# A change to a kernel

A Trainium2 kernel in raw Bass. Each change is traced through the code before it is run; then its result is given, and at the end why.

## The inputs

From the reference program:

~~~python
D_MODEL = 1024
BATCH = 1
SEQ = 512
DEPTH = 2
HEAD_DIM = 64
RET_HEADS = 4
DSA_HEADS = 4
DIL_HEADS = 8
RET_W = RET_HEADS * HEAD_DIM
DSA_W = DSA_HEADS * HEAD_DIM
DIL_W = DIL_HEADS * HEAD_DIM
D_MIX = RET_W + DSA_W + DIL_W
RET_CHUNK = 128
RET_ROPE_BASE = 10000.0
KV_LATENT = 128
IDX_HEADS = 8
IDX_DIM = 64
TOPK_MAX = 256
QUERY_BLOCK = 128
DIL_PATTERNS = ((128, 1), (512, 4), (2048, 16))
D_FF = 4 * D_MODEL
NORM_EPS = 1e-6
RET_COLS = 4 * RET_W
DSA_SIZES = (DSA_W, KV_LATENT, IDX_HEADS * IDX_DIM, IDX_DIM, IDX_HEADS)
DSA_COLS = sum(DSA_SIZES)
DIL_COLS = 3 * DIL_W
N_IN = RET_COLS + DSA_COLS + DIL_COLS
CHUNK = 64
Q_BLOCK = 128
FOX_HEADS = 8
FOX_HEAD_DIM = 64
FOX_WIDTH = FOX_HEADS * FOX_HEAD_DIM
POOL_WINDOWS = (2, 4, 8, 16)
POOL_GROUPS = len(POOL_WINDOWS)
POOL_WIDTH = D_MODEL - FOX_WIDTH
POOL_GROUP_DIM = POOL_WIDTH // POOL_GROUPS
EVEN_IN_WIDTH = 3 * FOX_WIDTH + FOX_HEADS + POOL_WIDTH
LRU_WIDTH = D_MODEL
LRU_HEADS = 4
CONV_WIDTH = 4
def setup_inputs(seed=0):
    out = dict(first_inputs(seed))
    for name, value in second_inputs(seed + 1).items():
        if name != "x":
            out[name + "_2"] = value
    return out
def setup_inputs(seed=0):
    import zlib
    import numpy as np
    out = dict(_drawn_inputs(seed))
    spreads = {}
    factors = {'ret_norm_w': 5.451,
     'dsa_kv_norm_w': 8.0,
     'od_conv_b_2': 3.669,
     'od_b_a_2': 56.383,
     'od_b_x_2': 23.049}
    for name, (base, spread) in spreads.items():
        noise = np.random.default_rng([zlib.crc32(name.encode()), seed]).standard_normal(out[name].shape)
        drawn = base * np.exp(spread * noise) if base else spread * noise
        out[name] = jnp.asarray(drawn.astype(out[name].dtype))
    for name, factor in factors.items():
        out[name] = (out[name] * factor).astype(out[name].dtype)
    return out
~~~

## The kernel

This version passes the check below. Parts that the changes do not touch are left out, as marked.

~~~python
from contextlib import ExitStack
from itertools import chain
import numpy as np
import concourse.bass as bass
from concourse import mybir
F32 = mybir.dt.float32
F32R = mybir.dt.float32r
ALU = mybir.AluOpType
ACT = mybir.ActivationFunctionType
P = 128
S = 512
TB = S // P
D = 1024
DB = D // P
HD = 64
DEPTH = 2
DEPTH2 = 2
RET_H, DSA_H, DIL_H, FOX_H, IDX_H = 4, 4, 8, 8, 8
TOPK = min(256, S // 4)
D_FF = 4096
# ... lines 21 to 28 left out
C_DSAQ, C_CKV, C_QIDX, C_KIDX, C_WIDX = 1024, 1280, 1408, 1920, 1984
C_DIL = 1992
N_IN = 3528
KT = 4
RING = 2
BANKS = 8
HALF = 4
T_IDENT, T_ONES, T_MEAN, T_ROT, T_LOGC, T_CAUSAL, T_POOL = 0, 128, 256, 384, 512, 1024, 1536
# ... lines 37 to 39 left out
def shape_tables():
# ... lines 41 to 53 left out
    count = ((dist >= 0) & (dist <= 128)).astype(int)
    for dil, in ((4,), (16,)):
        count = count + ((dist >= 0) & (dist % dil == 0)).astype(int)
# ... lines 57 to 73 left out
class Signal:
    def __init__(self, sem):
        self.sem = sem
        self.n = 0
    def by(self, ins, k=1):
        ins.then_inc(self.sem, k)
        self.n += k
        return ins
def build(nc, a, out):
    ctx = ExitStack()
    with ctx:
        at = [16512]
        def place(name, shape, dt=F32, where=None):
            size = int(np.prod(shape[1:])) * 4
            off = where
            if where is None:
                off = at[0]
                at[0] += -(-size // 32) * 32
                assert at[0] <= 229368, (name, at[0])
            t = nc.alloc_sbuf_tensor_at(name, shape, dt, offset=off)
            t_off[name] = off
            return t
        t_off = {}
        x = place("x", [P, DB, S])
        h_hi, h_lo = place("h_hi", [P, DB, S], F32R), place("h_lo", [P, DB, S], F32R)
        hid_hi, hid_lo = place("hid_hi", [P, DB, S], F32R), place("hid_lo", [P, DB, S], F32R)
        raw = [place(f"raw{i}", [P, KT, 512]) for i in range(RING)]
# ... lines 101 to 107 stand in the diff
        ssum = place("ssum", [P, S])
        p_more = place("p_more", [P, S])
        pT_more = place("pT_more", [P, S])
        stat = place("stat", [P, 4 * P])
        region = at[0]
        ident = tab[:, T_IDENT:T_IDENT + P]
        ones = tab[:, T_ONES:T_ONES + P]
        mean_m = tab[:, T_MEAN:T_MEAN + P]
        rot_m = tab[:, T_ROT:T_ROT + P]
        p_t = [place(f"p{i}", [P, S], where=t_off[n]) for i, n in enumerate(("sq0", "sq1", "ssum", "p_more"))]
        pT = [place(f"pT{i}", [P, TB, P], where=t_off[n]) for i, n in enumerate(("tmp0", "tmp1", "pT_more"))]
        post_t = [tmp[0], tmp[1], pT_more]
        on = place("on", [P, 8, HD], where=t_off["rstd"])
        sx, sn, sd, sr = (stat[:, 0:64], stat[:, 64:128], stat[:, 128:192], stat[:, 192:256])
        xin = place("xin", [P, TB, D], where=t_off["hid_hi"])
        ps = ctx.enter_context(nc.psum_tensor("ps", [P, BANKS, 512], F32))
        names = (
            "loaded0 loaded1 hi_split lo_split slot_used bank_ready bank_free consts small "
            "sq_ready sq_used ln_done rstd_ready normed h_hi_done h_lo_done "
            "dve_link act_link relu_ready hid_hi_done hid_lo_done v_ready "
# ... lines 128 to 134 stand in the diff
        def fresh():
            for n in names:
                sg[n] = Signal(sems[n])
        class Slot:
            def __init__(self, pieces, rows):
# ... lines 140 to 149 stand in the diff
                for n in tiles:
                    pieces, c = [], 0
                    for (col, wid) in cols:
                        src = w[r0 + P * done:r0 + P * (done + n), col:col + wid]
# ... lines 154 to 162 stand in the diff
            def group_pairs(self, parts, tiles):
                first = len(self.slots)
                done = 0
                for n in tiles:
                    pieces, c = [], 0
                    for w, col, wid in parts:
# ... lines 169 to 176 stand in the diff
            def used(self, s):
                for g, (first, tiles) in enumerate(self.groups):
                    if first <= s < first + len(tiles):
                        if s == first + len(tiles) - 1:
                            return "bank_ready", HALF * (g + 1)
                        before = sum(len(t) - 1 for _, t in self.groups[:g])
                        return "slot_used", before + s - first + 1
        def load_slot(sp, s, pieces, wait):
            if wait is not None:
                sp.wait_ge(sems["lo_split"], wait)
            for src, c, wid in pieces:
# ... lines 188 to 194 stand in the diff
                           ACT.Copy).then_inc(sems["hi_split"], 1)
        def split_lo(pool, s, rows, width, count):
            pool.wait_ge(sems["hi_split"], count)
            pool.tensor_tensor(w_lo[s % RING][:, 0:rows, 0:width], raw[s % RING][:, 0:rows, 0:width],
                               w_hi[s % RING][:, 0:rows, 0:width].bitcast(F32),
                               ALU.subtract).then_inc(sems["lo_split"], 1)
        def stream_sp(sp, st):
            for s, slot in enumerate(st.slots):
                load_slot(sp, s, slot.pieces, s - RING + 1 if s >= RING else None)
        def stream_hi(act, st, s):
            if s < len(st.slots):
                slot = st.slots[s]
                split_hi(act, s, slot.rows, slot.width, st.landed[s], st.used(s - RING) if s >= RING else None)
# ... lines 208 to 211 left out
        def group_tiles(pe, g, s0, tiles, blocks, act_hi, act_lo, half, k0=0, ready=None, before=None):
            k_at = k0
            total = sum(tiles)
            nb = len({b[0] for b in blocks})
            freed = HALF * g if before is None else BANKS + HALF * before
            for i, nk in enumerate(tiles):
                s = s0 + i
                r = (i + s0_ring(s0)) % RING
                pe.wait_ge(sems["lo_split"], s + 1)
                last_slot = i == len(tiles) - 1
                def tile(m, k):
# ... lines 223 to 236 left out
                    for q, (lh, rh) in enumerate(pairs):
                        mm = pe.matmul(o, lh, rh, start=first and q == 0 and off == 0, stop=last and q == 2,
# ... lines 239 to 241 left out
                    if last_slot and m == len(blocks) - 1:
                        mm.then_inc(sems["bank_ready"], HALF - nb + 1)
                    elif last_slot and blocks[m + 1][0] != bank:
                        mm.then_inc(sems["bank_ready"], 1)
                    elif not last_slot and m == len(blocks) - 1:
                        mm.then_inc(sems["slot_used"], 1)
# ... lines 248 to 259 left out
        def group(*args, **kw):
            for _ in group_tiles(*args, **kw):
                pass
        class Pace:
            def __init__(self, tiles, first, steps):
                self.tiles, self.first, self.steps = tiles, first, steps
            def upto(self, i):
                return max(0, min(self.tiles, -(-self.tiles * (i - self.first + 1) // self.steps)))
            def step_of(self, t):
                return next(i for i in range(self.first - 1, 100) if self.upto(i) >= t)
            def emit(self, i, tiles):
                for _ in range(self.upto(i) - self.upto(i - 1)):
                    next(tiles, None)
# ... lines 273 to 277 left out
        def stats_act(act, src, n, scale, ready=None, between=()):
# ... lines 279 to 288 left out
            act.wait_ge(sems["ssq_done"], n + 1)
# ... lines 290 to 300 left out
        def stats_pe(pe, n, bank):
# ... lines 302 to 306 left out
            pe.matmul(ps[:, bank, :], ones, ssum[:], start=True, stop=True).then_inc(sems["ssq_done"], 1)
# ... lines 308 to 326 left out
        def norm_post(dve, src, gain, n, m, n_next=None, x0=0):
# ... lines 328 to 332 left out
                    sg["post"].by(dve.scalar_tensor_tensor(out=post_t[k % 3][:], in0=src(k), scalar=gain(k),
                                                           in1=rstd[:], op0=ALU.mult, op1=ALU.mult))
                if n_next is not None and k >= 2:
                    stats_add(dve, n_next, k - 2)
        def norm_post_pool(pool, m):
            for k in range(DB):
                pool.wait_ge(sems["post"], DB * m + k + 1)
# ... lines 340 to 346 left out
        class Attention:
            def __init__(self, heads, q, k, v, bias, mix0, u0, b0, decay=None):
                self.H, self.q, self.k, self.v, self.bias = heads, q, k, v, bias
                self.mix0, self.u0, self.b0, self.decay = mix0, u0, b0, decay
                self.units = [(qb, h) for qb in range(TB) for h in range(heads)]
            SB, PB, TS = 2, 4, 3
            TURN, VAL = 3, 5
            def scores(self, pe, i):
# ... lines 355 to 361 left out
                mm = pe.matmul(o, self.q[p0:p0 + HD, h // 2, qb * P:(qb + 1) * P],
                               self.k[p0:p0 + HD, h // 2, 0:n], start=True, stop=self.decay is None)
                if self.decay is not None:
                    sel, negc = self.decay
                    mm = pe.matmul(o, sel[:, h * P:(h + 1) * P], negc[:, 0:n], start=False, stop=True)
                mm.then_inc(sems["s_ready"], 1)
            def turn(self, pe, i):
# ... lines 369 to 375 left out
                for kb in range(qb + 1):
                    mm = pe.transpose(ps[:, 2, kb * P:(kb + 1) * P],
                                      p_t[i % self.PB][:, kb * P:(kb + 1) * P], ident)
                mm.then_inc(sems["pT_ready"], 1)
            def values(self, pe, i):
# ... lines 381 to 385 left out
                for kb in range(qb + 1):
                    mm = pe.matmul(ps[:, 3, h * HD:(h + 1) * HD], pT[i % self.TS][:, kb, :],
                                   self.v[:, kb, h * HD:(h + 1) * HD], start=kb == 0, stop=kb == qb,
                                   skip_group_check=True)
                mm.then_inc(sems["pv_done"], 1)
            def back(self, pe, qb, turned):
                pe.wait_ge(sems["o_norm"], self.b0 + qb + 1)
                pe.wait_ge(sems["pT_copied"], self.u0 + turned)
                for j in range(self.H // 2):
                    mm = pe.transpose(ps[:, 2, j * P:(j + 1) * P],
                                      on[:, 2 * j:2 * j + 2, :].rearrange("p a b -> p (a b)"), ident)
                mm.then_inc(sems["oT_ready"], 1)
# ... lines 398 to 484 left out
        def causal(qb):
            return tab[:, T_CAUSAL + S - P - qb * P:T_CAUSAL + S]
        def logc(qb):
            return tab[:, T_LOGC + S - P - qb * P:T_LOGC + S]
# ... lines 489 to 494 left out
        def gain_view(v):
            return v.rearrange("(k p) -> p k", p=P)
# ... lines 497 to 517 stand in the diff
                stats_bank[0] = 0
                stats_act(act, lambda k: x[:, k, :], 0, 1.0 / D, ready=("x_copied", 2))
            @block.vector
            def _(dve):
                dve.memset(one[:], 1.0)
                dve.memset(eps_c, EPS).then_inc(sems["x_copied"], 1)
                for k in range(DB):
                    dve.wait_ge(sems["x_T"], k + 1)
                    dve.tensor_copy(x[:, k, :], ps[:, k, :]).then_inc(sems["x_copied"], 1)
# ... lines 527 to 530 left out
        def first_layer(L):
# ... lines 532 to 539 left out
            widx = place("widx", [P, TB, IDX_H])
            top8 = place("top8", [P, 8])
            head_w = stat[0:IDX_H, :]
            q_idx = place("q_idx", [P, 4, S], where=t_off["hid_hi"] + 4 * 2048)
            retqk = place("retqk", [P, 4, S])
            retv = place("retv", [P, TB, 256], where=t_off["hid_hi"])
# ... lines 546 to 548 left out
            rl = p_t
            rtab = place("rtab", [P, T_RET], where=t_off["h_hi"])
            st_b = [place(f"ret_st{i}", [P, S], where=t_off["h_lo"] + i * 2048) for i in range(4)]
# ... lines 552 to 560 stand in the diff
            st.group(w_in, [(C_DIL + 1024, 512)], kv)
            st.group(w_in, [(C_DSAQ, 256), (C_RET + 768, 256)], kv)
            st.group(w_in, [(C_RET, 512)], kv)
            st.group(w_in, [(C_RET + 512, 256)], kv)
            G_MIX = len(st.groups)
            for r0 in (512, 0):
                st.group(a["w_out"][L], [(0, 512)], [KT], r0=r0)
                st.group(a["w_out"][L], [(512, 512)], [KT], r0=r0)
            beside_groups = range(2, G_MIX + 2)
# ... lines 570 to 573 left out
            G0, S0 = len(st.groups), len(st.slots)
            U0 = sum(len(t) - 1 for _, t in st.groups)
            CH = D_FF // D
            land0 = list(st.need)
            TOK = lambda n: [(t, 0, n, t, 0) for t in range(TB)]
            dil = Attention(DIL_H, dil_q, dil_k, dil_v, logc, 4, 0, 0)
            dsa = Attention(DSA_H, dsaq, dsa_k, dsa_v,
# ... lines 581 to 598 stand in the diff
                        load_slot(sp, s, st.slots[s].pieces, s - RING + 1)
                        if s == 2 * G_MIX + 1:
                            sp.wait_ge(sems["bank_ready"], HALF * G_MIX)
                            sp.dma_start(rtab[:], a["rtab"]).then_inc(sems["consts"], 16)
                    with sp.Fori(0, CH) as c:
                        for j in range(8):
                            col = 512 * (j % 4 // 2)
                            if j < 4:
                                src = a["w_up"][L, 512 * (j % 2):512 * (j % 2) + 512, bass.ds(D * c + col, 512)]
                            else:
# ... lines 609 to 614 stand in the diff
                    with pool.Fori(0, CH) as c:
                        for j in range(8):
                            split_lo(pool, j, KT, 512, 8 * c + S0 + j + 1)
                @block.tensor
                def _(pe):
# ... lines 620 to 634 left out
                    for t in range(TB):
                        mm = pe.transpose(ps[:, 2, t * IDX_H:(t + 1) * IDX_H], head_w[:, t * P:(t + 1) * P],
                                          ident[0:IDX_H, 0:IDX_H])
                    mm.then_inc(sems["head_w_T"], 1)
                    for i, (qb, h) in enumerate(units):
# ... lines 640 to 647 left out
                        pe.matmul(ps[:, i % 3, 0:(qb + 1) * P], q_idx[p0:p0 + HD, h // 2, qb * P:(qb + 1) * P],
                                  kk[p0:p0 + HD, 0:(qb + 1) * P], start=True, stop=True).then_inc(sems["idx_ready"], 1)
# ... lines 650 to 654 left out
                    pe.wait_ge(sems["consts"], 16 * 2)
# ... lines 656 to 667 left out
                    pe.wait_ge(sems["mix_lo"], TB)
                    pe.wait_ge(sems["bias_ready"], 3)
# ... lines 670 to 672 left out
                    def retention(i):
                        out_a.emit(i, tiles_a)
                        if i == ROT:
                            pe.wait_ge(sems["bank_free"], BANKS + HALF * (G_MIX + 1))
# ... lines 677 to 712 left out
                    pe.wait_ge(sems["mix_lo"], 2 * TB)
# ... lines 714 to 724 left out
                    pe.wait_ge(sems["bank_free"], BANKS + HALF * (G0 + 4 * CH - 1))
                    stats_pe(pe, 2, HALF * (G0 % 2))
                @block.scalar
                def _(act):
# ... lines 729 to 809 left out
                    with act.Fori(0, CH - 1) as c:
                        chunk(c, False)
                    chunk(CH - 1, True)
                    stats_act(act, lambda k: x[:, k, :], 2, 1.0 / D,
# ... lines 814 to 820 stand in the diff
                        sg["bank_free"].by(dve.tensor_copy(o, ps[:, HALF * half_of(g) + m, 0:width]))
                    dve.wait_ge(sems["bank_ready"], HALF)
# ... lines 823 to 825 left out
                    sg["head_w"].by(dve.tensor_scalar(head_w, ps[0:IDX_H, 2, :], IDX_H ** -0.5 * HD ** -0.5, None,
# ... lines 827 to 883 left out
                    for qb in range(1, TB):
                        sg["bias_ready"].by(dve.tensor_scalar(sc[qb][:], sc[qb][:], -2e38, NEG, ALU.is_gt, ALU.mult))
                    dve.wait_ge(sems["bias_ready"], 3)
                    dve.wait_ge(sems["mix_lo"], TB)
                    def add_out(g, m):
                        b = 4 * ((g - G_MIX) % 2) + m
                        dve.wait_ge(sems["bank_ready"], HALF * g + m + 1)
# ... lines 891 to 898 stand in the diff
                            for j in (2 * (i - ROT), 2 * (i - ROT) + 1):
                                dve.wait_ge(sems["ret_rot"], j + 1)
# ... lines 901 to 905 left out
                        for u in (2 * (i - RET), 2 * (i - RET) + 1):
                            if 0 <= u < RET_H * TB:
                                h, kb = divmod(u, TB)
# ... lines 909 to 914 left out
                        if i == GN - 1:
                            for j in range(2):
                                dve.wait_ge(sems["ret_o"], 2 * TB * (j + 1))
# ... lines 918 to 938 left out
                    dve.wait_ge(sems["bank_free"], BANKS + HALF * (G_MIX + 2))
# ... lines 940 to 969 left out
                    with dve.Fori(0, CH - 1) as c:
                        chunk(c, False)
                    chunk(CH - 1, True)
                    stats_add(dve, 2, DB - 1)
        with nc.Fori(0, DEPTH) as L:
            first_layer(L)
            clear()
        acc = None
        def second_layer(layer):
            fresh()
# ... lines 980 to 987 stand in the diff
                F = 512
                st.group(w_in, [(3 * F, P)], kv)
                st.group(w_in, [(0, 512)], kv)
                st.group(w_in, [(F, 512)], kv)
                st.group(w_in, [(2 * F, 512)], kv)
                st.group(w_in, [(3 * F + FOX_H, 512)], kv)
                w_out = a["ev_w_out_2"][0]
                beside_groups = range(4, 7)
                for n in range(2):
                    st.group(w_out, [(512 * n, 512)], [KT], r0=512)
            else:
                w_in = a["od_w_in_2"][0]
# ... lines 1000 to 1011 left out
            CH = D_FF2 // 512
            R0 = CH * 512
            def up_group(col, width):
                st.group_pairs(((wg, col, width), (wu, col, width)), kv)
            up_group(R0, D_FF2 - R0)
            st.group(wd, [(0, 512)], [(D_FF2 - R0) // P], r0=R0)
            st.group(wd, [(512, 512)], [(D_FF2 - R0) // P], r0=R0)
            G0, S0 = len(st.groups), len(st.slots)
            GU = GM + 2
            U0 = sum(len(t) - 1 for _, t in st.groups)
            land0 = list(st.need)
            SL, GC = 6, 4
# ... lines 1024 to 1030 stand in the diff
            mb = lambda k: macc[:, k, :]
            SU = st.groups[GU][0]
# ... lines 1033 to 1043 stand in the diff
                fox = Attention(FOX_H, fq, fk, fv, causal, 0, 0, 0, decay=(sel, lf))
                pool_pace = Pace(32, 0, 14)
                PM = 18
                out_a, out_b = Pace(16, 24, 8), Pace(16, 32, 8)
            else:
# ... lines 1049 to 1052 left out
                i_t = [place(f"i_t{i}", [P, S], where=t_off[n]) for i, n in enumerate(("pT_more", "rstd"))]
                wa = place("wa", [P, 8, 256], where=t_off["hid_hi"] + 4 * 2048)
                wx = place("wx", [P, 8, 256], where=t_off["hid_lo"] + 4 * 2048)
# ... lines 1056 to 1081 stand in the diff
                    else:
                        for t, n in ((wa, "od_w_a_2"), (wx, "od_w_x_2")):
                            sp.dma_start(t[:], a[n][0].rearrange("h (b p) e -> p (h b) e", p=P)).then_inc(sems["consts"], 16)
                    for s in range(2, len(st.slots)):
                        load_slot(sp, s, st.slots[s].pieces, s - RING + 1)
                    with sp.Fori(0, CH) as c:
                        for j in range(SL):
                            s = SL * c + (S0 + j - RING + 1)
                            if j < 4:
                                rows = slice(512 * (j % 2), 512 * (j % 2) + 512)
                                col = bass.ds(512 * c + 256 * (j // 2), 256)
                                pieces = [(w[rows, col].rearrange("(k p) c -> p k c", p=P), 256 * q, 256)
                                          for q, w in enumerate((wg, wu))]
                            else:
# ... lines 1096 to 1101 stand in the diff
                    norm_post_pool(pool, 0)
                    stream_lo(pool, st, SU + 2, len(st.slots))
                    with pool.Fori(0, CH) as c:
                        for j in range(SL):
                            split_lo(pool, j, KT, 512, SL * c + (S0 + j + 1))
                    norm_post_pool(pool, 1)
                @block.tensor
                def _(pe):
# ... lines 1110 to 1117 left out
                    if even:
# ... lines 1119 to 1124 left out
                        pe.wait_ge(sems["consts"], 32)
                        pe.wait_ge(sems["f_done"], 1)
# ... lines 1127 to 1129 left out
                        def pooling(i):
                            pool_pace.emit(i, pool_tiles)
                            g = i - PM
                            if 0 <= g < 4:
                                pe.wait_ge(sems["pool_in"], g + 1)
                                pe.matmul(ps[:, 4 + g, :], pw[:, g, :], pooled[:, g, :], start=True,
                                          stop=True).then_inc(sems["pool_mm"], 1)
# ... lines 1137 to 1141 left out
                        pe.wait_ge(sems["mix_lo"], TB)
                    else:
# ... lines 1144 to 1147 left out
                        pe.wait_ge(sems["consts"], 32)
                        for u, (w, b) in enumerate(lru):
# ... lines 1150 to 1152 left out
                            for q in range(2):
                                mm = pe.matmul(ps[:, u % 4, :], (wa, wx)[w][:, 2 * (b // 2) + q, P * (b % 2):P * (b % 2) + P],
                                               xr[:, 2 * (b // 2) + q, :], start=q == 0, stop=q == 1)
                            mm.then_inc(sems["lru_mm"], 1)
# ... lines 1157 to 1175 left out
                    pe.wait_ge(sems["bank_free"], BANKS + HALF * (G0 + GC * CH - 1))
# ... lines 1177 to 1181 left out
                def _(act):
# ... lines 1183 to 1188 left out
                    if even:
                        for s in range(2, 4):
                            stream_hi(act, st, s)
                        act.wait_ge(sems["f_in"], 1)
                        alink(act, act.activation(lc[:], lf[:], ACT.Abs))
                        alink(act, act.activation(lc[:], lc[:], ACT.Exp, scale=-1.0))
                        sg["f_c"].by(act.activation(lc[:], lc[:], ACT.Ln, bias=1.0))
                        for s in range(4, 10):
                            stream_hi(act, st, s)
                        def pooling(i):
                            for s, step in ((10, pool_pace.step_of(16)), (11, pool_pace.step_of(32)),
                                            (12, out_a.step_of(16))):
# ... lines 1201 to 1203 left out
                            if 0 <= g < 4:
                                act.wait_ge(sems["pool_out"], g + 1)
                                sg["pool_hi"].by(act.activation(hid_hi[:, 4 + g, :], ub[g % 2][:, 16:], ACT.Copy))
# ... lines 1207 to 1213 stand in the diff
                        for s in range(2, 6):
                            stream_hi(act, st, s)
                        act.wait_ge(sems["f_done"], 1)
                        def gates(u0, u1):
                            for u in range(u0, u1):
# ... lines 1219 to 1222 left out
                                sg["lru_r"].by(act.activation(i_t[b % 2][:] if w else r8[:, b, :], ps[:, u % 4, :],
                                                              ACT.Sigmoid, bias=par[:, 5 + w, b:b + 1]))
# ... lines 1225 to 1305 left out
                    with act.Fori(0, CH - 1) as c:
                        chunk(c, False)
                    chunk(CH - 1, True)
                    stats_bank[N0 + 2] = stats_bank[N0 + 3] = HALF * (G0 % 2)
                    stats_act(act, ab, N0 + 2, 1.0 / D, ready=("bank_free", BANKS + HALF * (G0 + GC * CH - 2) + 1))
                    if even:
# ... lines 1312 to 1318 stand in the diff
                                                                  in1=rstd[:], op0=ALU.mult, op1=ALU.mult))
                            if k >= 1:
# ... lines 1321 to 1323 left out
                    norm_split_dve(dve, gb(0), 0 if even else None, 0)
# ... lines 1325 to 1327 left out
                    if even:
# ... lines 1329 to 1333 left out
                        dve.sem_inc(sems["f_in"], 1)
                        for m in range(4):
                            evac(1, m, fq[:, m, :])
                        dve.wait_ge(sems["f_c"], 1)
# ... lines 1338 to 1341 left out
                        sg["f_done"].by(dve.tensor_scalar(lf[:], lf[:], -1.0 / SCALE, None, ALU.mult))
# ... lines 1343 to 1345 left out
                        def pool_block(m):
# ... lines 1347 to 1349 left out
                            src, step, i = ub[0], 1, 1
                            while step < w:
                                link(dve, dve.tensor_tensor(ub[i][:, 16:], src[:, 16:], src[:, 16 - step:16 + S - step],
                                                            ALU.add))
                                src, step, i = ub[i], 2 * step, 3 - i
# ... lines 1355 to 1358 left out
                            sg["pool_in"].by(dve.tensor_tensor(pooled[:, m, 0:16], t16[:], ub[0][:, 16:32], ALU.subtract))
                            dve.wait_ge(sems["pool_in"], m + 1)
                        def pooling(i):
# ... lines 1362 to 1369 left out
                            if 0 <= g < 4:
                                dve.wait_ge(sems["pool_mm"], g + 1)
                                if g >= 2:
                                    dve.wait_ge(sems["pool_lo"], g - 1)
                                sg["pool_out"].by(dve.tensor_scalar(ub[g % 2][:, 16:], ps[:, 4 + g, :], psc[:, g:g + 1],
                                                                    None, ALU.mult))
# ... lines 1376 to 1383 left out
                    else:
                        for i in range(2):
                            link(dve, dve.memset(xp[i][:, 0:3], 0.0))
                        dve.wait_ge(sems["f_c"], 1)
# ... lines 1388 to 1390 left out
                        sg["f_done"].by(dve.tensor_scalar(sp8[:, 2, :], sp8[:, 0, :], -LRU_C, None, ALU.mult))
# ... lines 1392 to 1506 left out
        with nc.Block() as block:
            @block.tensor
            def _(pe):
                for t in range(TB):
                    for k in range(DB):
                        mm = pe.transpose(ps[:, 2 * t + k // 4, (k % 4) * P:(k % 4 + 1) * P], x[:, k, t * P:(t + 1) * P], ident)
                    mm.then_inc(sems["x_T"], 1)
            @block.vector
            def _(dve):
                for t in range(TB):
                    dve.wait_ge(sems["x_T"], t + 1)
                    dve.tensor_copy(xin[:, t, :].rearrange("p (a b) -> p a b", b=512),
                                    ps[:, 2 * t:2 * t + 2, :]).then_inc(sems["x_copied"], 1)
            @block.sync
            def _(sp):
                for t in range(TB):
                    sp.wait_ge(sems["x_copied"], t + 1)
                    sp.dma_start(out[0, t * P:(t + 1) * P, :], xin[:, t, :]).then_inc(sems["stored"], 16)
                if "dbg" in a:
                    sp.dma_start(a["dbg"], x[:]).then_inc(sems["stored"], 16)
                sp.wait_ge(sems["stored"], 16 * (TB + (1 if "dbg" in a else 0)))
def kernel(**inputs):
# ... lines 1529 to 1532 left out
    tab, rtab, sel = shape_tables()
    for name, v in dict(inputs, tab=tab, rtab=rtab, sel=sel).items():
        v = np.ascontiguousarray(v)
        arrays[f"in_{name}"] = v
        args[name] = nc.dram_tensor(f"in_{name}", v.shape, mybir.dt.from_np(v.dtype), kind="ExternalInput").ap()
# ... lines 1538 to 1541 left out
~~~

## The check

Each version is built for the chip and then run in the instruction-level simulator with its race detector on. The run must end, and the outputs must be finite and agree with the reference within bounds. A version can fail by a data race, a semaphore race, a deadlock, NaN or inf, wrong values, a read of memory that it has not written, or a refusal by the build. The simulator fills memory that was never written with NaN and refuses most reads of bytes that still belong to an earlier tile.

## Change 1, to the kernel above

~~~diff
--- before.py
+++ after.py
@@ -101,7 +101,10 @@
         w_hi = [place(f"w_hi{i}", [P, KT, 512], F32R) for i in range(RING)]
         w_lo = [place(f"w_lo{i}", [P, KT, 512], F32R) for i in range(RING)]
         tab = place("tab", [P, T_SHARED])
-        gains = place("gains", [P, 4, DB])
+        gains = place("gains", [P, 3, DB])
+        gains_2, gain_f = place("gains_2", [P, DEPTH2, 4, DB]), place("gain_f", [P, DB])
+        bf, psc = place("bf", [FOX_H, 1]), place("psc", [P, 4])
+        par = place("par", [P, 8, DB])
         sq = [place(f"sq{i}", [P, S]) for i in range(2)]
         rstd = place("rstd", [P, S])
         tmp = [place(f"tmp{i}", [P, S]) for i in range(2)]
@@ -128,7 +131,7 @@
             "idx_ready idx_relu idx_used kv_up kv_out ckv_in ckv_n ret_rot ret_rotd ret_s ret_p ret_o ret_hi ret_lo head_w head_w_T head_w_ready pool_hi pool_lo "
             "gn_in gn_mean gn_c gn_sq gn_var gn_rstd gn_out mix_hi mix_lo g_silu "
             "s_ready s_masked nmax p_ready pT_ready pT_copied pv_done o_norm oT_ready "
-            "ssq_done post x_T x_copied stored f_in f_c f_done pool_in pool_mm pool_out bias_ready "
+            "ssq_done post x_loaded0 x_loaded1 x_loaded2 x_loaded3 prefetched x_T x_copied stored f_in f_c f_done pool_in pool_mm pool_out bias_ready "
             "conv_done xi_done root_done lru_mm lru_r lru_t lru_a lru_b gelu_done y_done m_done xup").split()
         sems = {n: ctx.enter_context(nc.semaphore(n)) for n in names}
         sg = {}
@@ -140,10 +143,16 @@
                 self.pieces, self.rows = pieces, rows
                 self.width = sum(n for _, _, n in pieces)
         class Stream:
-            def __init__(self):
+            def __init__(self, there=0):
                 self.slots, self.groups = [], []
                 self.need = [0, 0]
                 self.landed = []
+                self.there = there
+            def land(self, pieces):
+                s = len(self.slots)
+                if s >= self.there:
+                    self.need[s % RING] += 16 * len(pieces)
+                self.landed.append(None if s < self.there else self.need[s % RING])
             def group(self, w, cols, tiles, r0=0):
                 first = len(self.slots)
                 done = 0
@@ -154,9 +163,7 @@
                         pieces.append((src.rearrange("(k p) c -> p k c", p=P), c, wid))
                         c += wid
                     s = Slot(pieces, n)
-                    r = len(self.slots) % RING
-                    self.need[r] += 16 * len(pieces)
-                    self.landed.append(self.need[r])
+                    self.land(pieces)
                     self.slots.append(s)
                     done += n
                 self.groups.append((first, list(tiles)))
@@ -169,8 +176,7 @@
                         src = w[P * done:P * (done + n), col:col + wid]
                         pieces.append((src.rearrange("(k p) c -> p k c", p=P), c, wid))
                         c += wid
-                    self.need[len(self.slots) % RING] += 16 * len(pieces)
-                    self.landed.append(self.need[len(self.slots) % RING])
+                    self.land(pieces)
                     self.slots.append(Slot(pieces, n))
                     done += n
                 self.groups.append((first, list(tiles)))
@@ -188,7 +194,8 @@
                 sp.dma_start(raw[s % RING][:, 0:src.shape[1], c:c + wid], src).then_inc(
                     sems[f"loaded{s % RING}"], 16)
         def split_hi(act, s, rows, width, landed, used):
-            act.wait_ge(sems[f"loaded{s % RING}"], landed)
+            if landed is not None:
+                act.wait_ge(sems[f"loaded{s % RING}"], landed)
             if used is not None:
                 act.wait_ge(sems[used[0]], used[1])
             act.activation(w_hi[s % RING][:, 0:rows, 0:width], raw[s % RING][:, 0:rows, 0:width],
@@ -497,21 +504,58 @@
         eps_c = place("eps", [P, 1])[:, 0:1]
         one, spare = place("one", [P, 1]), place("spare", [P, 1])
         region = at[0]
+        LATENT_COLS = [(C_CKV, P), (C_KIDX, HD), (C_KIDX, HD), (C_WIDX, IDX_H)]
+        def load_first(sp, L, sem, waits=(None, None)):
+            n = 0
+            for i, v in enumerate((a["attn_norm_w"], a["mlp_norm_w"])):
+                sp.dma_start(gains[:, i, :], gain_view(v[L]), allow_slow_non_contiguous=True).then_inc(sem, 16)
+            sp.dma_start(gains[:, 2, 0:2], a["ret_norm_w"][L].rearrange("(b h) d -> (h d) b", h=2),
+                         allow_slow_non_contiguous=True).then_inc(sem, 16)
+            sp.dma_start(gains[:, 2, 2:3], a["dsa_kv_norm_w"][L].rearrange("(p o) -> p o", o=1),
+                         allow_slow_non_contiguous=True).then_inc(sem, 16)
+            n += 4 * 16
+            for s in range(2):
+                if waits[s] is not None:
+                    sp.wait_ge(sems["lo_split"], waits[s])
+                c = 0
+                for col, wid in LATENT_COLS:
+                    src = a["w_in"][L, 512 * s:512 * s + 512, col:col + wid]
+                    sp.dma_start(raw[s][:, :, c:c + wid], src.rearrange("(k p) c -> p k c", p=P)).then_inc(sem, 16)
+                    c += wid
+                    n += 16
+            return n
         fresh()
         lens[:] = [DB]
         with nc.Block() as block:
             @block.sync
             def _(sp):
-                sp.dma_start(xin[:], a["x"][0].rearrange("(t p) d -> p t d", p=P)).then_inc(sems["small"], 16)
-                sp.dma_start(tab[:], a["tab"]).then_inc(sems["consts"], 16)
+                sp.dma_start(tab[:, 0:T_MEAN], a["tab"][:, 0:T_MEAN]).then_inc(sems["consts"], 16)
+                for t in range(TB):
+                    sp.dma_start(xin[:, t, :], a["x"][0, t * P:(t + 1) * P, :]).then_inc(sems[f"x_loaded{t}"], 16)
+                count = load_first(sp, 0, sems["small"])
+                sp.dma_start(tab[:, T_MEAN:], a["tab"][:, T_MEAN:]).then_inc(sems["small"], 16)
+                def small(dst, src):
+                    sp.dma_start(dst, src, allow_slow_non_contiguous=True).then_inc(sems["small"], 16)
+                for layer in range(DEPTH2):
+                    for i, n in enumerate(("mix_pre_g_2", "mix_post_g_2", "ffn_pre_g_2", "ffn_post_g_2")):
+                        small(gains_2[:, layer, i, :], gain_view(a[n][layer]))
+                small(gain_f[:], gain_view(a["final_norm_w"]))
+                small(bf[:], a["ev_b_f_2"][0].rearrange("(p o) -> p o", o=1))
+                small(psc[:], gain_view(a["ev_pool_scale_2"][0]))
+                for i in range(4):
+                    small(par[:, i, :], gain_view(a["od_conv_w_2"][0, i]))
+                for i, n in enumerate(("od_conv_b_2", "od_b_a_2", "od_b_x_2", "od_lam_2")):
+                    small(par[:, 4 + i, :], gain_view(a[n][0]))
+                sp.wait_ge(sems["small"], count + 16 * (1 + 4 * DEPTH2 + 3 + 8))
             @block.tensor
             def _(pe):
-                pe.wait_ge(sems["small"], 16)
                 pe.wait_ge(sems["consts"], 16)
-                for k in range(DB):
-                    for t in range(TB):
+                for t in range(TB):
+                    pe.wait_ge(sems[f"x_loaded{t}"], 16)
+                    for k in range(DB):
                         mm = pe.transpose(ps[:, k, t * P:(t + 1) * P], xin[:, t, k * P:(k + 1) * P], ident)
-                    mm.then_inc(sems["x_T"], 1)
+                        if t == TB - 1:
+                            mm.then_inc(sems["x_T"], 1)
                 stats_pe(pe, 0, 0)
             @block.scalar
             def _(act):
@@ -552,9 +596,9 @@
             gn = [place(f"gn{i}", [P, S], where=t_off["h_lo"] + (4 + i) * 2048) for i in range(2)]
             lens[:] = [1, DB, DB]
             w_in = a["w_in"][L]
-            st = Stream()
+            st = Stream(there=2)
             kv = [KT, KT]
-            st.group(w_in, [(C_CKV, P), (C_KIDX, HD), (C_KIDX, HD), (C_WIDX, IDX_H)], kv)
+            st.group(w_in, LATENT_COLS, kv)
             st.group(w_in, [(C_QIDX, 512)], kv)
             st.group(w_in, [(C_DIL, 512)], kv)
             st.group(w_in, [(C_DIL + 512, 512)], kv)
@@ -581,18 +625,12 @@
                             lambda q: causal(q) if q == 0 else sc[q][:], 2, TB * DIL_H, TB)
             idx_pace = Pace(2 * 32, 0, 24)
             dil_pace = Pace(3 * 32, 0, dil.steps() - 3)
-            out_a, out_b = Pace(16, 0, 4), Pace(16, 19, 5)
-            ROT, RET, GN = 5, 8, 17
+            out_a, out_b = Pace(16, 0, 3), Pace(16, 18, 6)
+            ROT, RET, GN = 4, 6, 15
             units = [(qb, h) for qb in range(1, TB) for h in range(IDX_H)]
             with nc.Block() as block:
                 @block.sync
                 def _(sp):
-                    for i, n in enumerate(("attn_norm_w", "mlp_norm_w")):
-                        sp.dma_start(gains[:, i, :], gain_view(a[n][L]), allow_slow_non_contiguous=True).then_inc(sems["small"], 16)
-                    sp.dma_start(gains[:, 2, 0:2], a["ret_norm_w"][L].rearrange("(b h) d -> (h d) b", h=2), allow_slow_non_contiguous=True).then_inc(sems["small"], 16)
-                    sp.dma_start(gains[:, 2, 2:3], a["dsa_kv_norm_w"][L].rearrange("(p o) -> p o", o=1), allow_slow_non_contiguous=True).then_inc(sems["small"], 16)
-                    load_slot(sp, 0, st.slots[0].pieces, None)
-                    load_slot(sp, 1, st.slots[1].pieces, None)
                     sp.dma_start(w_uk[:], a["dsa_w_uk"][L]).then_inc(sems["consts"], 16)
                     sp.dma_start(w_uv[:], a["dsa_w_uv"][L]).then_inc(sems["consts"], 16)
                     for s in range(2, len(st.slots)):
@@ -609,6 +647,9 @@
                                 src = a["w_down"][L, bass.ds(D * c + 512 * (j % 2), 512), col:col + 512]
                             load_slot(sp, j, [(src.rearrange("(k p) c -> p k c", p=P), 0, 512)],
                                       8 * c + S0 + j - RING + 1)
+                    total = S0 + 8 * CH
+                    n = load_first(sp, DEPTH - 1 - L, sems["prefetched"], (total - 1, total))
+                    sp.wait_ge(sems["prefetched"], n)
                 @block.gpsimd
                 def _(pool):
                     stream_lo(pool, st, 0, len(st.slots))
@@ -814,7 +855,6 @@
                               ready=("bank_free", BANKS + HALF * (G0 + 4 * CH - 2) + 1))
                 @block.vector
                 def _(dve):
-                    dve.wait_ge(sems["small"], 16 * 4)
                     norm_split_dve(dve, lambda k: gains[:, 0, k:k + 1], None, 0)
                     def evac(g, m, o, width=512):
                         dve.wait_ge(sems["bank_ready"], HALF * g + m + 1)
@@ -891,8 +931,9 @@
                         sg["bank_free"].by(dve.tensor_tensor(x[:, b, :], x[:, b, :], ps[:, HALF * half_of(g) + m, :],
                                                              ALU.add))
                     def retention(i):
-                        if 1 <= i <= 4:
-                            add_out(G_MIX, i - 1)
+                        for m in range(4):
+                            if out_a.step_of(4 * (m + 1)) + 1 == i:
+                                add_out(G_MIX, m)
                         if i == ROT:
                             dve.wait_ge(sems["consts"], 16 * 3)
                         if ROT <= i < ROT + 2:
@@ -980,8 +1021,7 @@
             at[0] = region
             even = layer == 0
             acc = place(f"acc{layer}", [P, DB, S])
-            gain_f = place(f"gain_f{layer}", [P, DB])
-            st = Stream()
+            st = Stream(there=0 if even else 2)
             kv = [KT, KT]
             if even:
                 w_in = a["ev_w_in_2"][0]
@@ -1024,7 +1064,7 @@
             lens[:] = [DB] * (5 if even else 3)
             N0 = 1 if even else 0
             TOK = [(t, 0, 512, t, 0) for t in range(TB)]
-            gb = lambda i: (lambda k: gains[:, i, k:k + 1])
+            gb = lambda i: (lambda k: gains_2[:, layer, i, k:k + 1])
             xb = lambda k: x[:, k, :]
             ab = lambda k: acc[:, k, :]
             macc = place("macc", [P, DB, S], where=t_off["h_lo"]) if even else acc
@@ -1033,11 +1073,9 @@
             if even:
                 fq, fk = place("fq", [P, 4, S]), place("fk", [P, 4, S])
                 fv = place("fv", [P, TB, 512])
-                bf = place("bf", [FOX_H, 1])
                 lf, lc = place("lf", [FOX_H, S]), place("lc", [FOX_H, S])
                 sel = place("sel_t", [FOX_H, FOX_H * P], where=t_off["acc0"])
                 pw = place("pw", [P, 4, P], where=t_off["acc0"] + 4096)
-                psc = place("psc", [P, 4])
                 pooled = place("pooled", [P, 4, S], where=t_off["acc0"] + 4096 + 2048)
                 ub = [place(f"ub{i}", [P, 16 + S]) for i in range(3)]
                 t16 = place("t16", [P, 16])
@@ -1056,26 +1094,13 @@
                 lru = [(w, 2 * hd + e) for hd in range(4) for w in range(2) for e in range(2)]
                 lru_pace = Pace(40, 0, len(lru))
                 xp = [place(f"xp{i}", [P, 3 + S + 1]) for i in range(2)]
-                par = place("par", [P, 8, DB])
                 sp8 = place("sp8", [P, 3, DB])
             with nc.Block() as block:
                 @block.sync
                 def _(sp):
-                    def small(dst, src):
-                        sp.dma_start(dst, src, allow_slow_non_contiguous=True).then_inc(sems["small"], 16)
-                    for i, n in enumerate(("mix_pre_g_2", "mix_post_g_2", "ffn_pre_g_2", "ffn_post_g_2")):
-                        small(gains[:, i, :], gain_view(a[n][layer]))
-                    small(gain_f[:], gain_view(a["final_norm_w"]))
                     if even:
-                        small(bf[:], a["ev_b_f_2"][0].rearrange("(p o) -> p o", o=1))
-                        small(psc[:], gain_view(a["ev_pool_scale_2"][0]))
-                    else:
-                        for i in range(4):
-                            small(par[:, i, :], gain_view(a["od_conv_w_2"][0, i]))
-                        for i, n in enumerate(("od_conv_b_2", "od_b_a_2", "od_b_x_2", "od_lam_2")):
-                            small(par[:, 4 + i, :], gain_view(a[n][0]))
-                    load_slot(sp, 0, st.slots[0].pieces, None)
-                    load_slot(sp, 1, st.slots[1].pieces, None)
+                        load_slot(sp, 0, st.slots[0].pieces, None)
+                        load_slot(sp, 1, st.slots[1].pieces, None)
                     if even:
                         sp.dma_start(sel[:], a["sel"]).then_inc(sems["consts"], 16)
                         sp.dma_start(pw[:], a["ev_pool_w_2"][0].rearrange("g d e -> d g e")).then_inc(sems["consts"], 16)
@@ -1096,6 +1121,12 @@
                                 src = wd[bass.ds(512 * c, 512), 512 * (j - 4):512 * (j - 4) + 512]
                                 pieces = [(src.rearrange("(k p) c -> p k c", p=P), 0, 512)]
                             load_slot(sp, j, pieces, s)
+                    if even:
+                        for s in range(2):
+                            sp.wait_ge(sems["lo_split"], S0 + SL * CH - 1 + s)
+                            src = a["od_w_in_2"][0, 512 * s:512 * s + 512, D:D + 512]
+                            sp.dma_start(raw[s][:], src.rearrange("(k p) c -> p k c", p=P)).then_inc(sems["prefetched"], 16)
+                        sp.wait_ge(sems["prefetched"], 32)
                 @block.gpsimd
                 def _(pool):
                     stream_lo(pool, st, 0, SU + 2)
@@ -1207,7 +1238,6 @@
                         fox.scalar(act, 0, pooling)
                         nxt = 13
                     else:
-                        act.wait_ge(sems["small"], 16 * 13)
                         alink(act, act.activation(sp8[:, 0, :], par[:, 7, :], ACT.Abs))
                         alink(act, act.activation(sp8[:, 0, :], sp8[:, 0, :], ACT.Exp, scale=-1.0))
                         sg["f_c"].by(act.activation(sp8[:, 0, :], sp8[:, 0, :], ACT.Ln, bias=1.0))
@@ -1312,7 +1342,6 @@
                         stats_act(act, xb, N0 + 3, 1.0 / D, ready=("xup", DB * (N0 + 1) + 1))
                 @block.vector
                 def _(dve):
-                    dve.wait_ge(sems["small"], 16 * (7 if even else 13))
                     if even:
                         for k in range(DB):
                             sg["xup"].by(dve.scalar_tensor_tensor(out=x[:, k, :], in0=x[:, k, :], scalar=gain_f[:, k:k + 1],
~~~

### Trace

1. Hunks in order.
- Persistent SBUF: `gains` becomes [P,3,DB]; `gains_2`, `gain_f`, `bf`, `psc` and `par` move in before `region`.
- Semaphores added: `x_loaded0..3`, `prefetched`.
- `Stream(there)` and `land`: slots below `there` get `landed` None and no `need`; `split_hi` skips that wait.
- Prologue: `load_first` into `gains` and `raw`; `x` loaded in four pieces; `tab` in two; small parameters on `small`; PE transposes t-major.
- First layer: `Stream(there=2)`; `out_a`, `out_b`, ROT, RET, GN moved; SP loads and the DVE `small` wait removed; a prefetch after the SP loop; `add_out` steps computed.
- Second layer: odd stream has `there=2`; gains come from `gains_2`; small loads and waits removed; the even layer prefetches `od_w_in_2`.

2. Persistent bytes. Old `gains` 128; new 96 + 256 + 32 + 32 + 32 + 256 = 704, growth 576. The first layer pays 576; even drops `gain_f`, `bf`, `psc`, net 480; odd drops `gain_f`, `par`, net 288. `T_SHARED` and several tiles are left out, so no total can be formed. Does any overlay cover the new tiles? They stand between `tab` and `sq0`; the printed overlays on `sq0`, `ssum`, `p_more`, `tmp0`, `rstd`, `hid_hi` and `h_lo` start elsewhere and are no larger than those buffers. No overlap shows.

3. Prologue counts. `load_first` gives 4·16 + 2·4·16 = 192. After it come 1 `tab` tail, 8 `gains_2`, then `gain_f`, `bf`, `psc`, then 4 + 4 `par`: 20 DMAs, 320. The wait is `count + 16 * (1 + 4 * DEPTH2 + 3 + 8)` = 192 + 320 = 512, every increment. The Trainium skill's DMA page says only the full increment means the data has landed; this wait takes the full sum. The block ends after it, so later blocks read landed data.

4. Which part of `tab` does the prologue need early? `consts` 16 covers columns 0 to 255: `ident` 0–127 and `ones` 128–255. Transposes use `ident`, `stats_pe` uses `ones`. `mean_m`, `rot_m` and the masks come later, after the block. Closed.

5. Transposes t-major. PE waits `x_loaded0` before t=0, which writes column 0–127 of banks 0..7; t=3 writes columns 384–511 and increments `x_T` once per k, eight in all. DVE waits k+1 and copies bank k. At k=0 the four quarters are complete, since the skill's TensorE page says matmuls complete in program order. PE is then in bank 1 or higher, so no bank is shared with the copy. `stats_pe` reuses bank 0 as before, on the sum that DVE forms after its copies; its waits are left out and unaltered.

6. Do streams still count right? In the first layer slots 0 and 1 leave `need` at [0,0]; slot 2 makes need[0] = 16 × its pieces, and SP issues `load_slot` from s=2 only. `land` is called before `slots.append`, so s is the new index in both grouping functions. `land0 = list(st.need)` follows the same sums. Slots 0 and 1 skip the load wait, and their `used` is None because s < RING; the bytes came before the block boundary. Shapes: 128 + 64 + 64 + 8 = 264 columns, rows 0–511 and 512–1023, the same `LATENT_COLS` as the group.

7. Prefetch in the first layer. Total = S0 + 8·CH, with CH = 4. S0 is even, since the loop uses j for the ring slot. Waits are total−1 for raw[0] and total for raw[1]. The last even slot is total−2, its `lo_split` makes total−1; the last odd makes total. The subtraction by Pool follows `hi_split`, so both readers of each buffer are done. `prefetched` gets 192 and SP waits for 192 before the block ends.

8. Are `gains` overwritten too early? Those four DMAs come before the total−1 wait, but after the last `load_slot`, which waited 8·3 + S0 + 7 − 1 = S0 + 30. That count's slot S0+29 needed its hi split, which waits for PE to finish slot S0+27, and PE's matmuls there consume the normalized h or what follows from it. The MLP norm's reads of `gains[:, 1]`, and all earlier reads of rows 0 and 2, lie before that in the chain DVE → PE → ACT → Pool → SP. Ordered.

9. Layer index `DEPTH - 1 - L`: L=0 fetches layer 1; L=1 fetches layer 0, harmless. After L=1 the even layer has `there=0`, and its slot 0 load is issued by SP after the `prefetched` wait. The next iteration needs clears of `prefetched`; `clear()` follows each layer, its body left out. Whether the expression takes an int minus L is a builder matter that no printed line settles.

10. Pace of `out_a`: old upto 4, 8, 12, 16; new ceil(16(i+1)/3) = 6, 11, 16. step_of(4)=0, (8)=1, (12)=2, (16)=2, so `add_out` runs m0 at 1, m1 at 2, m2 and m3 at 3. ROT is 4: PE waits there for `BANKS + HALF * (G_MIX + 1)`, met by DVE's step 3. The old plan had additions through 4 and ROT 5, the same one-step lag. No cycle.

11. ROT 4, RET 6: rotation takes steps 4 and 5, four halves j = 0..3; units start at 6, where the old plan had one idle step. DVE's `ret_rot` waits are for PE steps at or before the same one on the printed lines. The PE waits at RET are left out. Units: 16 at two a step, 6..13; DVE's `GN - 1` = 14, where old had 8..15 and 16. Same distance.

12. `out_b`: 18..23 with upto 3, 6, 8, 11, 14, 16, against old 19..23 with 4, 7, 10, 13, 16. At 19 new is 6, at 23 both are 16, never behind. Retention ends two steps earlier while `out_b` starts one earlier, so it gains a step. The slot and bank waits remain those of `group_tiles`.

13. Second layer. Index check of `par`: 0–3 conv weights, 4 conv bias, 5 and 6 b_a and b_x, 7 lambda; readers use `par[:, 5 + w]` and `par[:, 7]`. The removed `small` waits guarded only bytes now landed in step 3. Even prefetch: waits S0 + 6·CH − 1 and S0 + 6·CH, raw[0] and raw[1], increments 32, waited 32. It loads columns 1024–1535 of `od_w_in_2`; the odd first group is left out, so its match is unseen.

14. Weighing. No printed line fails. The riskiest new access is the gains and `raw` prefetch beside the last FFN chunk; SP's `lo_split` waits order it. The residue is the space total, the int minus L, the unseen odd group and hidden retention waits. A pass is the forecast.

Verdict before the run: it passes the check (chance of passing: 77 in 100).

### Result

The version passed the check.

## Why change 1 passed

A near version failed with a semaphore race:

~~~text
SemaphoreRace: PE (I-133) waits for semaphore $162 x_loaded >= 16, which can be met by SP (I-92) (incremented it to 16) and also by SP (I-95) (incremented it to 64): on hardware the wait may pass after either.
~~~

From that version to this one:

~~~diff
--- before.py
+++ after.py
@@ -132,5 +132,5 @@
             "gn_in gn_mean gn_c gn_sq gn_var gn_rstd gn_out mix_hi mix_lo g_silu "
             "s_ready s_masked nmax p_ready pT_ready pT_copied pv_done o_norm oT_ready "
-            "ssq_done post x_loaded prefetched x_T x_copied stored f_in f_c f_done pool_in pool_mm pool_out bias_ready "
+            "ssq_done post x_loaded0 x_loaded1 x_loaded2 x_loaded3 prefetched x_T x_copied stored f_in f_c f_done pool_in pool_mm pool_out bias_ready "
             "conv_done xi_done root_done lru_mm lru_r lru_t lru_a lru_b gelu_done y_done m_done xup").split()
         sems = {n: ctx.enter_context(nc.semaphore(n)) for n in names}
@@ -532,5 +532,5 @@
                 sp.dma_start(tab[:, 0:T_MEAN], a["tab"][:, 0:T_MEAN]).then_inc(sems["consts"], 16)
                 for t in range(TB):
-                    sp.dma_start(xin[:, t, :], a["x"][0, t * P:(t + 1) * P, :]).then_inc(sems["x_loaded"], 16)
+                    sp.dma_start(xin[:, t, :], a["x"][0, t * P:(t + 1) * P, :]).then_inc(sems[f"x_loaded{t}"], 16)
                 count = load_first(sp, 0, sems["small"])
                 sp.dma_start(tab[:, T_MEAN:], a["tab"][:, T_MEAN:]).then_inc(sems["small"], 16)
@@ -552,5 +552,5 @@
                 pe.wait_ge(sems["consts"], 16)
                 for t in range(TB):
-                    pe.wait_ge(sems["x_loaded"], 16 * (t + 1))
+                    pe.wait_ge(sems[f"x_loaded{t}"], 16)
                     for k in range(DB):
                         mm = pe.transpose(ps[:, k, t * P:(t + 1) * P], xin[:, t, k * P:(k + 1) * P], ident)
~~~

The place that could most easily have broken is the staged read of the input. Four DMAs fill `xin[:, t, :]`, and PE transposes piece t before the later pieces need have landed. Each DMA now increments `sems[f"x_loaded{t}"]`, and PE waits `pe.wait_ge(sems[f"x_loaded{t}"], 16)`, so only one DMA can meet each wait.

The near version put all four on `x_loaded` and waited `16 * (t + 1)`. Its message says the wait for 16 can be met by I-92 (to 16) and also by I-95 (to 64). The count therefore does not say which piece landed. The Trainium skill's DMA page supports the rule: up to 16 engines finish independently, DMAs are not FIFO, and early completions of a later DMA can fill an earlier wait, so each in-flight slot needs its own semaphore.

The other two counters on which this change puts several DMAs in flight, `small` and `prefetched`, are waited at their whole sum on the printed lines. `small` reaches 192 + 320 = 512 before the block ends. `prefetched` reaches 192 in each first-layer pass and 32 in the even layer. The first layer's prefetch into `raw` waits on `lo_split` at `total - 1` and `total`, and the even layer's at `S0 + SL * CH - 1 + s`. In the prologue `consts` has one DMA, covering `ident` and `ones`.

On a chip. No chip run of this version is shown, and a pass in the simulator leaves that open.

The trace in hindsight. The forecast was right. Steps 3 and 5 come nearest the deciding point: step 3 accepts `small` because its wait takes the full sum of 512, and step 5 pairs t=0 with `x_loaded0`. Step 5 does not ask why four semaphores are needed, so the near version's race is not closed by name, and step 14 names the `raw` prefetch as riskiest instead.

Steps 8, 9, 11 and 13 rest partly on left-out lines: the chunk bodies, `clear()`, the PE waits at RET and the odd layer's first group. The pass settles, for this build and simulator run, the space total, the `DEPTH - 1 - L` index and the odd group's match.

To carry over. When one load is split into several DMAs consumed piece by piece, check that each intermediate wait names a semaphore only its own DMA increments, or that every increment it does not count is ordered after the wait or after the increments it counts; a shared count is sound where the wait takes the full sum.
